# Attention phase: vector and GpSimd follow-up work (softmax normalisation, low-half splits, output sums) is queued and issued one merged step later

A Trainium2 kernel in Tile, reviewed for correctness before it was run.

## The reference

~~~python
import math
import numpy as np
import jax
import jax.numpy as jnp
from jax import lax
D_MODEL = 1024
BATCH = 1
SEQ = 512
DEPTH = 2
N_A_LAYERS = DEPTH // 2
N_B_LAYERS = DEPTH - N_A_LAYERS
DN_ALPHA = (2.0 * DEPTH) ** 0.25
DN_BETA = (8.0 * DEPTH) ** -0.25
LN_EPS = 1e-5
FFN_DIM = int(math.ceil(8 * D_MODEL / 3 / 256)) * 256
SGU_HIDDEN = 4 * D_MODEL
SGU_HALF = SGU_HIDDEN // 2
SGU_GROUPS = 8
SGU_GROUP_DIM = SGU_HALF // SGU_GROUPS
SGU_CHUNK = 128
N_HEADS = 16
N_KV_GROUPS = 4
HEADS_PER_GROUP = N_HEADS // N_KV_GROUPS
HEAD_DIM = D_MODEL // N_HEADS
CMP_LEN = 32
CMP_STRIDE = 16
PHI_HIDDEN = 256
SEL_LEN = 64
SEL_TOP_N = 8
N_LOCAL_BLOCKS = 2
WINDOW = 512
NSA_Q_BLOCK = 32
N_KV_SLOTS = 6
REL_BUCKETS = 32
REL_MAX_DIST = 128
NEG = -1e30
kernel_name = 'yoco_gmlp_nsa_macaron_deepnorm'
def layer_norm(x, g, b):
    xf = x.astype(jnp.float32)
    mu = jnp.mean(xf, axis=-1, keepdims=True)
    var = jnp.mean(jnp.square(xf - mu), axis=-1, keepdims=True)
    y = (xf - mu) * lax.rsqrt(var + LN_EPS)
    return (y * g.astype(jnp.float32) + b.astype(jnp.float32)).astype(x.dtype)
def post_norm(x, sub, g, b):
    return layer_norm(DN_ALPHA * x + sub, g, b)
def swiglu(x, w1, w3, w2):
    return (jax.nn.silu(x @ w1) * (x @ w3)) @ w2
def rel_bucket(dist):
    n = jnp.maximum(dist, 0)
    max_exact = REL_BUCKETS // 2
    nf = jnp.maximum(n, 1).astype(jnp.float32)
    large = max_exact + (jnp.log(nf / max_exact) / math.log(REL_MAX_DIST / max_exact)
                         * (REL_BUCKETS - max_exact)).astype(jnp.int32)
    return jnp.where(n < max_exact, n, jnp.minimum(large, REL_BUCKETS - 1))
def chunked_sgu_mixer(x, w_in, ln_g, ln_b, w_s, b_s, w_out):
    B, S, _ = x.shape
    z = jax.nn.gelu(x @ w_in, approximate=False)
    u, v = jnp.split(z, 2, axis=-1)
    v = layer_norm(v, ln_g, ln_b)
    n_chunks = S // SGU_CHUNK
    v = v.reshape(B, n_chunks, SGU_CHUNK, SGU_GROUPS, SGU_GROUP_DIM)
    causal = jnp.tril(jnp.ones((SGU_CHUNK, SGU_CHUNK), dtype=bool))
    w = jnp.where(causal[None], w_s, jnp.zeros_like(w_s))
    mixed = jnp.einsum('gts,bnsgc->bntgc', w, v) + b_s.T[None, None, :, :, None]
    return (u * mixed.reshape(B, S, SGU_HALF)) @ w_out
def compress(kv, pe, w1, b1, w2):
    B, S, G, Dh = kv.shape
    n_sub = CMP_LEN // CMP_STRIDE
    n_chunks = S // CMP_STRIDE
    n_cmp = n_chunks - n_sub + 1
    chunks = kv.reshape(B, n_chunks, CMP_STRIDE, G, Dh)
    blocks = jnp.concatenate([chunks[:, i:i + n_cmp] for i in range(n_sub)], axis=2)
    blocks = blocks + pe[None, None, :, None, :]
    flat = blocks.transpose(0, 1, 3, 2, 4).reshape(B, n_cmp, G, CMP_LEN * Dh)
    return jax.nn.gelu(flat @ w1 + b1, approximate=False) @ w2
def nsa_shared_kv(h, kv_w, cmp_pe, cmp_w1, cmp_b1, cmp_w2):
    B, S, _ = h.shape
    kv = (h @ kv_w).reshape(B, S, N_KV_SLOTS, N_KV_GROUPS, HEAD_DIM)
    k_cmp = compress(kv[:, :, 0], cmp_pe[0], cmp_w1[0], cmp_b1[0], cmp_w2[0])
    v_cmp = compress(kv[:, :, 1], cmp_pe[1], cmp_w1[1], cmp_b1[1], cmp_w2[1])
    n_sel = S // SEL_LEN
    k_sel = kv[:, :, 2].reshape(B, n_sel, SEL_LEN, N_KV_GROUPS, HEAD_DIM).transpose(0, 3, 1, 2, 4)
    v_sel = kv[:, :, 3].reshape(B, n_sel, SEL_LEN, N_KV_GROUPS, HEAD_DIM).transpose(0, 3, 1, 2, 4)
    pad = ((0, 0), (WINDOW, 0), (0, 0), (0, 0))
    k_win = jnp.pad(kv[:, :, 4], pad)
    v_win = jnp.pad(kv[:, :, 5], pad)
    return (k_cmp, v_cmp, k_sel, v_sel, k_win, v_win)
def masked_softmax(s, mask):
    p = jax.nn.softmax(jnp.where(mask, s, NEG), axis=-1)
    return jnp.where(mask, p, 0.0)
def cmp_to_sel_overlap(n_cmp, n_sel):
    i = np.arange(n_cmp)[:, None]
    j = np.arange(n_sel)[None, :]
    ov = (i * CMP_STRIDE < (j + 1) * SEL_LEN) & (i * CMP_STRIDE + CMP_LEN > j * SEL_LEN)
    return ov.astype(np.float32)
def nsa_mixer(h, shared, w_qg, w_o, rel_table):
    k_cmp, v_cmp, k_sel, v_sel, k_win, v_win = shared
    B, S, _ = h.shape
    G, HG, Dh, QB = N_KV_GROUPS, HEADS_PER_GROUP, HEAD_DIM, NSA_Q_BLOCK
    qg = h @ w_qg
    q = qg[..., :N_HEADS * Dh].reshape(B, S, G, HG, Dh) * (Dh ** -0.5)
    gates = jax.nn.sigmoid(qg[..., N_HEADS * Dh:]).reshape(B, S, G, HG, 3)
    n_qb = S // QB
    n_cmp = k_cmp.shape[1]
    n_sel = k_sel.shape[2]
    n_top = min(SEL_TOP_N, n_sel)
    overlap = jnp.asarray(cmp_to_sel_overlap(n_cmp, n_sel))
    cmp_end = jnp.arange(n_cmp, dtype=jnp.int32) * CMP_STRIDE + (CMP_LEN - 1)
    sel_ids = jnp.arange(n_sel, dtype=jnp.int32)
    b_idx = jnp.arange(B)[:, None, None]
    g_idx = jnp.arange(G)[None, :, None]
    g_idx4 = jnp.arange(G)[None, :, None, None]
    tbl_g = rel_table.reshape(REL_BUCKETS, G, HG)
    def head_bias(dist):
        return rel_table[rel_bucket(dist)].reshape(dist.shape + (G, HG)).transpose(2, 3, 0, 1).astype(jnp.float32)
    def block(args):
        q_b, g_b, q0 = args
        t = q0 + jnp.arange(QB, dtype=jnp.int32)
        dist_c = t[:, None] - cmp_end[None, :]
        mask_c = dist_c >= 0
        s_c = jnp.einsum('bqghd,bngd->bghqn', q_b, k_cmp).astype(jnp.float32) + head_bias(dist_c)
        p_c = masked_softmax(s_c, mask_c)
        o_c = jnp.einsum('bghqn,bngd->bqghd', p_c.astype(v_cmp.dtype), v_cmp)
        imp = jnp.einsum('bghqn,nj->bgqj', p_c, overlap)
        cur = t // SEL_LEN
        valid = sel_ids[None, :] <= cur[:, None]
        forced = valid & ((sel_ids[None, :] == 0) | (sel_ids[None, :] > cur[:, None] - N_LOCAL_BLOCKS))
        imp = jnp.where(forced, -NEG, jnp.where(valid, imp, NEG))
        _, idx = lax.top_k(imp, n_top)
        flat = idx.reshape(B, G, QB * n_top)
        k_g = k_sel[b_idx, g_idx, flat].reshape(B, G, QB, n_top * SEL_LEN, Dh)
        v_g = v_sel[b_idx, g_idx, flat].reshape(B, G, QB, n_top * SEL_LEN, Dh)
        pos = (idx[..., None] * SEL_LEN + jnp.arange(SEL_LEN, dtype=jnp.int32)).reshape(B, G, QB, n_top * SEL_LEN)
        dist_s = t[None, None, :, None] - pos
        mask_s = (dist_s >= 0)[:, :, None]
        bias_s = tbl_g[rel_bucket(dist_s), g_idx4].transpose(0, 1, 4, 2, 3).astype(jnp.float32)
        s_s = jnp.einsum('bqghd,bgqkd->bghqk', q_b, k_g).astype(jnp.float32) + bias_s
        p_s = masked_softmax(s_s, mask_s)
        o_s = jnp.einsum('bghqk,bgqkd->bqghd', p_s.astype(v_g.dtype), v_g)
        k_w = lax.dynamic_slice_in_dim(k_win, q0, WINDOW + QB, axis=1)
        v_w = lax.dynamic_slice_in_dim(v_win, q0, WINDOW + QB, axis=1)
        pos_w = q0 - WINDOW + jnp.arange(WINDOW + QB, dtype=jnp.int32)
        dist_w = t[:, None] - pos_w[None, :]
        mask_w = (dist_w >= 0) & (dist_w < WINDOW) & (pos_w[None, :] >= 0)
        s_w = jnp.einsum('bqghd,bkgd->bghqk', q_b, k_w).astype(jnp.float32) + head_bias(dist_w)
        p_w = masked_softmax(s_w, mask_w)
        o_w = jnp.einsum('bghqk,bkgd->bqghd', p_w.astype(v_w.dtype), v_w)
        return g_b[..., 0:1] * o_c + g_b[..., 1:2] * o_s + g_b[..., 2:3] * o_w
    q_blocks = q.reshape(B, n_qb, QB, G, HG, Dh).swapaxes(0, 1)
    g_blocks = gates.reshape(B, n_qb, QB, G, HG, 3).swapaxes(0, 1)
    starts = jnp.arange(n_qb, dtype=jnp.int32) * QB
    out = lax.map(block, (q_blocks, g_blocks, starts))
    out = out.swapaxes(0, 1).reshape(B, S, N_HEADS * Dh)
    return out @ w_o
def setup_inputs(seed: int = 0) -> dict:
    key = jax.random.key(seed)
    ks = jax.random.split(key, 24)
    f32 = jnp.float32
    def nrm(k, shape, scale):
        return jax.random.normal(k, shape, f32) * scale
    kv_scale = jnp.array([1.0, DN_BETA, 1.0, DN_BETA, 1.0, DN_BETA], f32)[None, :, None]
    kv_w = (nrm(ks[13], (D_MODEL, N_KV_SLOTS, N_KV_GROUPS * HEAD_DIM), D_MODEL ** -0.5) * kv_scale)
    return {
        'x': nrm(ks[0], (BATCH, SEQ, D_MODEL), 1.0),
        'rel_table': nrm(ks[1], (REL_BUCKETS, N_HEADS), 0.5),
        'ln_g': 1.0 + nrm(ks[2], (DEPTH, 3, D_MODEL), 0.05),
        'ln_b': nrm(ks[3], (DEPTH, 3, D_MODEL), 0.02),
        'ffn_w1': nrm(ks[4], (DEPTH, 2, D_MODEL, FFN_DIM), D_MODEL ** -0.5),
        'ffn_w3': nrm(ks[5], (DEPTH, 2, D_MODEL, FFN_DIM), D_MODEL ** -0.5),
        'ffn_w2': nrm(ks[6], (DEPTH, 2, FFN_DIM, D_MODEL), DN_BETA * FFN_DIM ** -0.5),
        'sgu_w_in': nrm(ks[7], (N_A_LAYERS, D_MODEL, SGU_HIDDEN), D_MODEL ** -0.5),
        'sgu_ln_g': 1.0 + nrm(ks[8], (N_A_LAYERS, SGU_HALF), 0.05),
        'sgu_ln_b': nrm(ks[9], (N_A_LAYERS, SGU_HALF), 0.02),
        'sgu_w_s': nrm(ks[10], (N_A_LAYERS, SGU_GROUPS, SGU_CHUNK, SGU_CHUNK), 0.05),
        'sgu_b_s': 1.0 + nrm(ks[11], (N_A_LAYERS, SGU_GROUPS, SGU_CHUNK), 0.05),
        'sgu_w_out': nrm(ks[12], (N_A_LAYERS, SGU_HALF, D_MODEL), DN_BETA * SGU_HALF ** -0.5),
        'kv_w': kv_w.reshape(D_MODEL, N_KV_SLOTS * N_KV_GROUPS * HEAD_DIM),
        'cmp_pe': nrm(ks[14], (2, CMP_LEN, HEAD_DIM), 0.5),
        'cmp_w1': nrm(ks[15], (2, CMP_LEN * HEAD_DIM, PHI_HIDDEN), (CMP_LEN * HEAD_DIM) ** -0.5),
        'cmp_b1': nrm(ks[16], (2, PHI_HIDDEN), 0.02),
        'cmp_w2': nrm(ks[17], (2, PHI_HIDDEN, HEAD_DIM), PHI_HIDDEN ** -0.5),
        'nsa_w_qg': nrm(ks[18], (N_B_LAYERS, D_MODEL, N_HEADS * HEAD_DIM + 3 * N_HEADS), D_MODEL ** -0.5),
        'nsa_w_o': nrm(ks[19], (N_B_LAYERS, N_HEADS * HEAD_DIM, D_MODEL), DN_BETA * (N_HEADS * HEAD_DIM) ** -0.5),
    }
def reference(x, rel_table, ln_g, ln_b, ffn_w1, ffn_w3, ffn_w2, sgu_w_in, sgu_ln_g, sgu_ln_b, sgu_w_s,
              sgu_b_s, sgu_w_out, kv_w, cmp_pe, cmp_w1, cmp_b1, cmp_w2, nsa_w_qg, nsa_w_o):
    h = x
    shared = None
    for layer in range(DEPTH):
        if layer == N_A_LAYERS:
            shared = nsa_shared_kv(h, kv_w, cmp_pe, cmp_w1, cmp_b1, cmp_w2)
        h = post_norm(h, 0.5 * swiglu(h, ffn_w1[layer, 0], ffn_w3[layer, 0], ffn_w2[layer, 0]),
                      ln_g[layer, 0], ln_b[layer, 0])
        if layer < N_A_LAYERS:
            a = layer
            mix = chunked_sgu_mixer(h, sgu_w_in[a], sgu_ln_g[a], sgu_ln_b[a], sgu_w_s[a], sgu_b_s[a], sgu_w_out[a])
        else:
            bl = layer - N_A_LAYERS
            mix = nsa_mixer(h, shared, nsa_w_qg[bl], nsa_w_o[bl], rel_table)
        h = post_norm(h, mix, ln_g[layer, 1], ln_b[layer, 1])
        h = post_norm(h, 0.5 * swiglu(h, ffn_w1[layer, 1], ffn_w3[layer, 1], ffn_w2[layer, 1]),
                      ln_g[layer, 2], ln_b[layer, 2])
    return h
_drawn_inputs = setup_inputs
def setup_inputs(seed=0):
    import zlib
    import numpy as np
    out = dict(_drawn_inputs(seed))
    spreads = {}
    factors = {'rel_table': 4.711,
     'sgu_ln_g': 21.43,
     'sgu_ln_b': 51.509,
     'sgu_b_s': 5.0,
     'cmp_b1': 24.036}
    for name, (base, spread) in spreads.items():
        noise = np.random.default_rng([zlib.crc32(name.encode()), seed]).standard_normal(out[name].shape)
        drawn = base * np.exp(spread * noise) if base else spread * noise
        out[name] = jnp.asarray(drawn.astype(out[name].dtype))
    for name, factor in factors.items():
        out[name] = (out[name] * factor).astype(out[name].dtype)
    return out
~~~

## The kernel before

This version passed the check below.

Parts that the change does not touch are left out, as marked.

~~~python
import itertools
import math
from contextlib import ExitStack
import concourse.bass as bass
import concourse.tile as tile
from concourse import mybir
from concourse.masks import make_identity
from concourse._compat import with_exitstack
F32 = mybir.dt.float32
F32R = mybir.dt.float32r
AF = mybir.ActivationFunctionType
ALU = mybir.AluOpType
PSUM = bass.MemoryType.PSUM
DRAM = bass.MemoryType.DRAM
P = 128
S = 512
D = 1024
NT = S // P
KD = D // P
FFN = 2816
NF = FFN // P
SGU_HALF = 2048
NSG = SGU_HALF // P
HEADS = 16
GROUPS = 4
HG = 4
DH = 64
NCMP = 31
PHI = 256
ALPHA = (2.0 * 2) ** 0.25
EPS = 1e-5
EPS_RES = EPS / (ALPHA * ALPHA)
NEG = -1e30
NREV = 640
NB = 5
NRAW = 3
NSUM = 4
NSLAB = 24
NPLAIN = 2
TAIL = 4
NLOC = 2
WARM = 10
LAG = 4
ORDER = ((0, 1, 3, 2), (0, 1, 3, 2), (0, 1, 3, 2), (0, 1, 2, 3))
FILL0 = (3, 3, 3, 3, 2, 2, 0, 0)
FILL = (2, 2, 2, 2, 2, 2, 2, 2)
TAGS = ("AA", "AA", "BB", "CD")
TURN = "BBD"
NK = 1
NU = 4
# ... lines 51 to 68 left out
):
    nc = tc.nc
    pool = lambda name, bufs, **kw: ctx.enter_context(tc.tile_pool(name=name, bufs=bufs, **kw))
# ... lines 72 to 77 left out
    def bank(tag, name):
        return psum.tile([P, 512], F32, tag=tag, name=name, bufs={"A": 4, "B": 2, "C": 1, "D": 1}[tag])
    ident = const.tile([P, P], F32, name="ident")
    make_identity(nc, ident)
    half_neg = const.tile([P, 1], F32, name="half_neg")
    nc.vector.memset(half_neg, -0.5)
    x_sb = const.tile([P, NT, D], F32, name="x_sb")
    xhi = const.tile([P, 4, 4, 256], F32R, name="xhi")
    xlo = const.tile([P, 4, 4, 256], F32R, name="xlo")
    def slab(name):
        return slabs.tile([P, S], F32, tag="slab", name=name, bufs=NSLAB)
    def feat_rows(x, k, c0=0, c1=S):
# ... lines 90 to 93 left out
        return x[:, kb + 2 * j, k % 4, c0 - 256 * j:c1 - 256 * j]
    def split(hi, lo, src, sub=nc.vector):
        nc.scalar.activation(hi, src, AF.Copy)
        sub.tensor_tensor(lo, src, hi.bitcast(F32), op=ALU.subtract)
    class Stream:
# ... lines 99 to 127 left out
        def load(self, n=None):
            while self.loaded < (n or len(self.loads)):
# ... lines 130 to 134 left out
                if kind == 2:
                    raw = self.sums_pool.tile([P, 1024], F32, tag="sum", name=f"raw{i}", bufs=NSUM)
                else:
                    raw = stream.tile([P, 1024], F32, tag=f"raw{kind}", name=f"raw{i}", bufs=NRAW)
# ... lines 139 to 187 left out
        def new_sums(self):
            return [self.sums_pool.tile([P, 1024], F32, tag="sum", name=f"sum{n}", bufs=NSUM) for n in (31, 24)]
        def pump(self, n=NB):
            while self.cut < len(self.jobs) and (self.cut in self.local or self.ring < n):
# ... lines 192 to 198 left out
                hi = src.tile([P, 1024], F32R, tag="whi", name=f"whi{i}", bufs=bufs)
                lo = src.tile([P, 1024], F32R, tag="wlo", name=f"wlo{i}", bufs=bufs)
# ... lines 201 to 245 left out
    def rstd_of(var, eps):
        ve = small.tile([P, 1], F32, tag="ve", name="ve")
        nc.vector.tensor_scalar(ve, var, eps, None, op0=ALU.add)
        rs = small.tile([P, 1], F32, tag="rs", name="rs")
# ... lines 250 to 259 left out
    def ln_tile(t, acc, c, gb, last, keep):
        st = small.tile([P, 2, 6], F32, tag="st", name="st")
# ... lines 262 to 266 left out
        mv = small.tile([P, 2], F32, tag="mv", name="mv")
# ... lines 268 to 280 left out
        for h in range(2):
# ... lines 282 to 288 left out
            if keep:
                x = slab(f"xf{t}{h}")
                nc.scalar.activation(x, pt, AF.Copy)
                kept[b, t % 2] = x.rearrange("p (k m) -> p k m", k=4)
    def down(n, rows, c, src, own=None, last=False, keep=False):
        acc = [[bank(TAGS[t][h], f"acc{t}{h}") for h in range(2)] for t in range(NT)]
        def step(t, j, a, w, halves=(0, 1)):
# ... lines 296 to 327 left out
    def split_rows(pool, tiles, first):
        def rows(j):
            if j == 0:
                hi, lo = first
            else:
                hi = pool.tile([P, S], F32R, tag="shi", name="shi", bufs=TAIL + 2)
                lo = pool.tile([P, S], F32R, tag="slo", name="slo", bufs=TAIL + 2)
# ... lines 335 to 350 left out
    def combos(x, fp, own=False, later=False):
        new = lambda n: [fp.tile([P, 4, 256], F32R, tag=f"x{n}{h}", name=f"x{n}{h}", bufs=1) for h in ("hi", "lo")]
# ... lines 353 to 378 left out
    def double(x, out):
        first = [ws.take() for _ in range(2)]
        s24 = [ws.take() for _ in range(2)]
        half = lambda u, h: [a[:, h * 512:(h + 1) * 512].rearrange("p (k m) -> p k m", k=4) for a in u]
        pp = [bank("A", f"p{s}")[:, :256] for s in range(2)]
        qq = [bank("B", f"q{s}")[:, :256] for s in range(2)]
# ... lines 385 to 392 left out
        for s in range(2):
            product(pp[s], half(first[s], 0), x["b11"], True)
            nc.scalar.activation(tmp[s][0], pp[s], AF.Copy)
        for s in range(2):
            product(qq[s], half(first[s], 1), x["b21"], True)
            nc.vector.tensor_tensor(tmp[s][0], tmp[s][0], qq[s], op=ALU.add)
        ws.free(2)
        s31 = [ws.take() for _ in range(2)]
        for s in range(2):
            product(pp[s], half(s24[s], 0), x["t2"], False)
            nc.scalar.activation(tmp[s][1], pp[s], AF.Copy)
        for s in range(2):
            product(rr[s], half(s31[s], 1), x["t1"], True)
            nc.scalar.activation(tmp[s][2], rr[s], AF.Copy)
        for s in range(2):
            product(pp[s], half(s31[s], 0), x["t3"], False)
            nc.vector.tensor_tensor(tmp[s][2], tmp[s][2], pp[s], op=ALU.add)
            second_half[s]()
        ws.free(2)
        last = ws.take()
        for s in range(2):
            product(rr[s], half(s24[s], 1), x["b22"], False)
            nc.vector.tensor_tensor(tmp[s][1], tmp[s][1], rr[s], op=ALU.add)
        ws.free(2)
        for s in range(2):
# ... lines 418 to 420 left out
    def blocks_of(t1, t2, t3):
        blk = lambda b: (xhi[:, b], xlo[:, b])
        return dict(b11=blk(0), b21=blk(1), b22=blk(3), t1=t1, t2=t2, t3=t3, t4=blk(2))
    def ffn(idx, last=False, first=False, keep=False):
        hts = []
        def gate(f, pa, pb):
            h = slab(f"h{f}")
            nc.scalar.activation(h, pa, AF.Silu)
            nc.vector.tensor_tensor(h, h, pb, op=ALU.mult)
            hts.append(h)
        with tc.tile_pool(name=f"up{idx}", bufs=2, reuse_waits="tile") as fp:
            ws.sums_pool = fp
            ws.spare.append(ws.new_sums())
            if not first:
                pss = halves("pab")
                x32 = lambda b, e: kept.pop((b, e))
                t1, t2, t3, t4 = combos(x32, fp)
                gate(0, pss[0], pss[1])
                gate(1, pss[2], pss[3])
            else:
                x32 = lambda b, e: xf[:, 4 * (b % 2):4 * (b % 2) + 4, 256 * (b // 2) + e * P:256 * (b // 2) + e * P + P]
                pss = [bank(tag, "pab") for tag in "AACD"]
                for k in range(KD):
                    if k % 2 == 0:
                        w = [a.rearrange("p (k f m) -> p k f m", k=2, f=4) for a in ws.take()]
                    for f in range(4):
                        out = pss[f].rearrange("p (j n) -> p j n", j=2)
                        xk = feat_rows(xhi, k), feat_rows(xlo, k)
                        for i, (st, mv) in enumerate(((0, 0), (0, 1), (1, 0))):
                            nc.tensor.matmul(out, w[st][:, k % 2, f, :], xk[mv], start=k == 0 and i == 0,
# ... lines 451 to 463 left out
            def gated(_):
                tmp = fp.tile([P, 768], F32, tag="tmp", name="tmp", bufs=4)
                h = slab(f"h{len(hts)}")
                hts.append(h)
                def first_half(ps):
                    nc.scalar.activation(h[:, :256], ps, AF.Silu, scale=-1.0)
                    nc.vector.tensor_tensor(h, h, tmp[:, :512], op=ALU.mult)
                return (tmp[:, :512], tmp[:, 512:],
                        lambda: nc.scalar.activation(h[:, 256:], tmp[:, 512:], AF.Silu, scale=-1.0), first_half)
            while len(hts) < NF:
                double(x, gated)
                if first and len(hts) == 4:
                    for t in range(NT):
                        nc.sync.dma_start(x_sb[:, t, :], x_tok[t])
            ws.sums_pool = None
        with tc.tile_pool(name=f"dn{idx}", bufs=2, reuse_waits="tile") as fp:
            down(NF, split_rows(fp, hts, early_row(hts[0])), 0.5 / ALPHA, lnp[idx], fp, last, keep)
    def sgu(idx):
        us = [None] * NSG
        with tc.tile_pool(name="sgu", bufs=2, reuse_waits="tile") as sp:
            ws.sums_pool = sp
            for j, ps in enumerate(halves("pu")):
                us[j] = slab(f"u{j}")
                nc.scalar.activation(us[j], ps, AF.Gelu)
            t1, t2, t3, t4 = combos(lambda b, e: kept.pop((b, e)), sp, True)
            wst = sp.tile([P, 8, P], F32, tag="wst", name="wst", bufs=1)
            nc.sync.dma_start(wst, w_s)
            for g in range(8):
                nc.gpsimd.affine_select(wst[:, g, :], wst[:, g, :], pattern=[[1, P]], compare_op=ALU.is_ge,
                                        fill=0.0, base=0, channel_multiplier=-1)
            bst = sp.tile([P, 8, P], F32, tag="bst", name="bst", bufs=1)
            nc.sync.dma_start(bst, bass.AP(tensor=b_s.tensor, offset=b_s.offset, ap=[[0, P], [1, 8 * P]]))
            gb = sp.tile([P, 2, NSG], F32, tag="gb", name="gbf", bufs=1)
# ... lines 497 to 499 left out
            stats = sp.tile([P, NT, 4, 6], F32, tag="stats", name="stats", bufs=1)
            v = [[None] * NT for _ in range(4)]
            mvs = []
            def product(ps, b, start):
# ... lines 504 to 518 left out
            def plus(c, t, ps):
                nc.vector.tensor_tensor(v[c][t], v[c][t], ps, op=ALU.add)
            for c in (0, 2):
                pp = [bank("A", "pv") for _ in range(2)]
# ... lines 523 to 525 left out
                for e in range(2):
                    nc.scalar.activation(new(c, e), pp[e], AF.Copy)
                product(qq, x["b21"], True)
                for e in range(2):
# ... lines 530 to 532 left out
                for e in range(2):
                    nc.scalar.activation(new(c, 2 + e), pp[e], AF.Copy)
                product(rr, x["t1"], True)
                for e in range(2):
                    nc.scalar.activation(new(c + 1, 2 + e), rr[e], AF.Copy)
                product(pp, x["t3"], False)
                for e in range(2):
# ... lines 540 to 549 left out
            ones = small.tile([P, P], F32, tag="ones", name="ones", bufs=1)
            nc.vector.memset(ones, 1.0)
            rw = [slab(f"rw{h}").rearrange("p (g t) -> p g t", g=4) for h in range(2)]
            for h in range(2):
                ps = bank("B", "prw")
                nc.tensor.matmul(ps, ones, wst[:, 4 * h:4 * h + 4, :].rearrange("p g t -> p (g t)"), start=True,
                                 stop=True)
                nc.scalar.activation(rw[h], ps.rearrange("p (g t) -> p g t", g=4), AF.Copy)
            for t in range(NT):
                mv = small.tile([P, 2], F32, tag="mvv", name="mvv", bufs=NT)
                nc.vector.bn_aggr(mv, stats[:, t, :, :])
                rs = rstd_of(mv[:, 1:2], EPS)
                nb = small.tile([P, 1], F32, tag="nb", name="nb", bufs=NT)
                nc.vector.scalar_tensor_tensor(nb, mv[:, 0:1], -1.0, rs, op0=ALU.mult, op1=ALU.mult)
                mvs.append((rs, nb))
            def normal(c):
                for t in range(NT):
                    nc.scalar.activation(v[c][t], v[c][t], AF.Identity, scale=mvs[t][0], bias=mvs[t][1])
            def mixed(j, m):
# ... lines 569 to 573 left out
                b = sp.tile([P, P], F32, tag="b", name="b")
                nc.vector.scalar_tensor_tensor(b, rw[g // 4][:, g % 4, :], gb[:, 1, j:j + 1], bst[:, g, :],
                                               op0=ALU.mult, op1=ALU.add)
                nc.vector.scalar_tensor_tensor(m.rearrange("p (n t) -> p n t", n=NT),
                                               ps.rearrange("p (n t) -> p n t", n=NT), gb[:, 0, j:j + 1],
                                               b.unsqueeze(1).to_broadcast([P, NT, P]), op0=ALU.mult, op1=ALU.add)
                return m
            def mix(j):
                m = mixed(j, sp.tile([P, S], F32, tag="m", name="m", bufs=1))
                nc.vector.tensor_tensor(us[j], us[j], m, op=ALU.mult)
            def plain(j):
                ps = bank("A", "pu")
# ... lines 586 to 589 left out
            def pair(j):
                def out(s):
                    a, b = us[j + 2 * s], us[j + 2 * s + 1] = slab(f"u{j + 2 * s}"), slab(f"u{j + 2 * s + 1}")
                    def first_half(ps):
                        nc.scalar.activation(b[:, :256], ps, AF.Gelu, scale=-1.0)
                        nc.scalar.activation(a, a, AF.Gelu)
                    return a, b[:, 256:], lambda: nc.scalar.activation(b[:, 256:], b[:, 256:], AF.Gelu,
                                                                       scale=-1.0), first_half
                double(x, out)
            normal(0)
            plain(4)
            plain(5)
            for j in range(4):
                mix(j)
            normal(1)
            pair(6)
            for j in range(4, 8):
                mix(j)
            normal(2)
            pair(10)
            normal(3)
            for j in range(8, NSG - 2):
                mix(j)
            first = early_row(us[0])
            ms = [mixed(j, slab("m")) for j in range(NSG - 2, NSG)]
            for j, m in zip(range(NSG - 2, NSG), ms):
                plain(j)
                nc.vector.tensor_tensor(us[j], us[j], m, op=ALU.mult)
            ws.sums_pool = None
        with tc.tile_pool(name="dnsgu", bufs=2, reuse_waits="tile") as sp:
            down(NSG, split_rows(sp, us, first), 1.0 / ALPHA, lnp[idx], sp, keep=True)
    v_dr = dram.tile([P, NT, 1024], F32, name="v_dr")
    k_dr = dram.tile([2, 2, 2, P, S], F32, name="k_dr")
    rev_dr = dram.tile([HEADS, NREV], F32, name="rev_dr")
    skew_dr = [dram.tile([P, NREV], F32, name=f"skew_dr{h}") for h in range(HEADS)]
    kc, vc = [], []
    def rel_bias(kp):
        rl = small.tile([32, HEADS], F32, tag="rl", name="rl", bufs=1)
        nc.sync.dma_start(rl, rel)
        oh = kp.tile([P, D], F32, tag="cw", name="oh", bufs=4)
# ... lines 630 to 632 left out
        rv = kp.tile([P, D], F32, tag="cw", name="rv", bufs=4)
# ... lines 634 to 640 left out
    def shared_kv():
        kvc = pool("kvc", 1)
        kc.extend(kvc.tile([P, GROUPS, 32], F32R, name=f"kc{i}") for i in range(2))
        vc.append(kvc.tile([P, GROUPS, 2, DH], F32R, name="vc"))
        with tc.tile_pool(name="kv", bufs=2, reuse_waits="tile") as kp:
            pe = kp.tile([P, 2, 2, 16], F32, tag="pe", name="pe", bufs=1)
            nc.sync.dma_start(pe, cmp_pe)
            b1 = kp.tile([P, 2, 2], F32, tag="b1", name="b1", bufs=1)
            nc.sync.dma_start(b1, cmp_b1)
            w2 = kp.tile([P, 2, 2, P], F32, tag="w2", name="w2", bufs=1)
# ... lines 651 to 653 left out
            for t in range(NT):
                ps = bank("A", "pv")
                tokmajor(ps, us, t)
                vv = kp.tile([P, 8, 2, DH], F32R, tag="vv", name="vv")
                split(vv[:, :, 0, :], vv[:, :, 1, :], ps.rearrange("p (c d) -> p c d", c=8))
                nc.sync.dma_start(v_dr[:, t, :], vv.rearrange("p c h d -> p (c h d)").bitcast(F32))
            ws.free(4)
            rel_bias(kp)
            fls = []
            for kv in range(2):
                fl = kp.tile([P, 16, GROUPS, NCMP], F32, tag="fl", name="fl")
                fls.append(fl)
                for gp in range(2):
                    ps = bank("A", "pc")
                    feat(ps, ws.take())
                    ws.free()
                    for e in range(2):
                        r = slice(e * DH, e * DH + DH)
                        for par in range(2):
                            src = ps[r, :].rearrange("p (n j b) -> p b j n", j=8, b=2)[:, par]
                            o = slice(par * DH, par * DH + DH)
                            for jh in range(2):
                                nc.vector.tensor_tensor(
                                    fl[o, 8 * jh:8 * jh + 8, 2 * gp + e, :], src[:, :, jh:jh + NCMP],
                                    pe[r, kv, par, 8 * jh:8 * jh + 8].unsqueeze(2).to_broadcast([DH, 8, NCMP]),
                                    op=ALU.add)
            for br in range(2):
                for gp in range(2):
# ... lines 682 to 684 left out
                    hi = kp.tile([P, 512], F32R, tag="hi", name="khi")
                    lo = kp.tile([P, 512], F32R, tag="lo", name="klo")
                    split(hi, lo, ps)
                    nc.sync.dma_start(k_dr[br, gp, 0], hi.bitcast(F32))
                    nc.sync.dma_start(k_dr[br, gp, 1], lo.bitcast(F32))
            NC4 = GROUPS * NCMP
            for kv in range(2):
                flat = fls[kv].rearrange("p j g n -> p j (g n)")
                pss = [bank("B", "ph"), bank("B", "ph")]
                for q in range(4):
                    cw = kp.tile([P, D], F32, tag="cw", name="cw", bufs=4)
# ... lines 696 to 702 left out
                for m in range(2):
                    hd = kp.tile([P, NC4], F32, tag="hd", name="hd", bufs=4)
                    nc.scalar.activation(hd, pss[m][:, :NC4], AF.Gelu, bias=b1[:, kv, m:m + 1])
                    hid.append(hd)
                ps = bank("C", "pc2")
                if kv == 0:
                    for m in range(2):
                        nc.tensor.matmul(ps[:, :NC4], w2[:, 0, m, :], hid[m], start=m == 0, stop=m == 1)
                    pv = ps[:, :NC4].rearrange("p (g n) -> p g n", g=GROUPS)
                    for d, c in ((slice(0, NCMP), slice(0, NCMP)), (slice(NCMP, 32), slice(NCMP - 1, NCMP))):
                        split(kc[0][:, :, d], kc[1][:, :, d], pv[:, :, c])
                else:
                    for g in range(GROUPS):
                        for m in range(2):
                            nc.tensor.matmul(ps[:NCMP, g * DH:(g + 1) * DH], hid[m][:, g * NCMP:(g + 1) * NCMP],
                                             w2[:, 1, m, 0:DH], start=m == 0, stop=m == 1)
                    split(vc[0][:NCMP, :, 0, :], vc[0][:NCMP, :, 1, :],
                          ps[:NCMP, :GROUPS * DH].rearrange("p (g d) -> p g d", g=GROUPS))
    def nsa(idx):
        with tc.tile_pool(name="nsa", bufs=2, reuse_waits="tile") as ap:
            qs = [None] * HEADS
            def queries(j, ps):
                for e in range(2):
                    r, o = slice(e * DH, e * DH + DH), slice(DH - e * DH, P - e * DH)
                    q = ap.tile([P, S], F32R, tag="qs", name=f"qs{2 * j + e}", bufs=8)
                    nc.scalar.activation(q[r, :], ps[r, :], AF.Copy, scale=DH ** -0.5)
                    nc.vector.scalar_tensor_tensor(q[o, :], ps[r, :], DH ** -0.5, q[r, :].bitcast(F32),
                                                   op0=ALU.mult, op1=ALU.subtract)
                    qs[2 * j + e] = q
            us = [ws.take() for _ in range(3)]
# ... lines 733 to 737 left out
            gt = slab("gt")
            nc.scalar.activation(gt, pss[0], AF.Copy)
            pg = bank("B", "pgt")
            for t in range(NT):
                nc.tensor.transpose(pg[:, t * P:(t + 1) * P], gt[:, t * P:(t + 1) * P], ident)
            gates = ap.tile([P, 3, HEADS, NT], F32, tag="gates", name="gates", bufs=1)
            nc.scalar.activation(gates.rearrange("p b h t -> p t h b"),
                                 pg.rearrange("p (t c) -> p t c", t=NT)[:, :, :3 * HEADS]
                                 .rearrange("p t (h b) -> p t h b", b=3), AF.Exp, scale=-1.0)
            nc.vector.tensor_scalar(gates, gates, 1.0, 1.0e37, op0=ALU.add, op1=ALU.min)
            nc.vector.reciprocal(gates, gates)
            nc.gpsimd.affine_select(gates[:, 0, :, 0], gates[:, 0, :, 0], pattern=[[0, HEADS]],
                                    compare_op=ALU.is_ge, fill=0.0, base=-31, channel_multiplier=1)
            queries(0, pss[1])
            queries(1, pss[2])
            env = {}
            def load_group(g):
                gp, r0 = g // 2, (g % 2) * DH
                ks, vt, ub = [], [], []
                for hh in range(HG):
                    u = ap.tile([P, S], F32, tag=f"u{hh}", name=f"u{hh}", bufs=1) if hh < 2 else slab("u")
                    sk = skew_dr[g * HG + hh][:, :]
                    nc.sync.dma_start(u, bass.AP(tensor=sk.tensor, offset=sk.offset + P - 1,
                                                 ap=[[NREV - 1, P], [1, S]]))
                    ub.append(u)
                for br in range(2):
                    kk = []
                    for hl in range(2):
                        k = ap.tile([P, 32 * (1 - br) + S], F32R, tag=f"k{br}{hl}", name=f"k{br}{hl}", bufs=NK)
                        if br == 0:
                            nc.gpsimd.tensor_copy(k[:, :32], kc[hl][:, g, :].bitcast(F32))
                        for half in range(2):
                            nc.sync.dma_start(k[half * DH:half * DH + DH, 32 * (1 - br):].bitcast(F32),
                                              k_dr[br, gp, hl, r0:r0 + DH, :])
                        kk.append(k)
                    ks.append(kk)
                    v = ap.tile([P, NT, P], F32R, tag=f"v{br}", name=f"v{br}", bufs=1)
                    c0 = (br * GROUPS + g) * P
                    nc.sync.dma_start(v.bitcast(F32), v_dr[:, :, c0:c0 + P])
                    vt.append(v)
                env[g] = ks, vt, ub
            def stats():
                return (small.tile([P, HG], F32, tag="mn", name="mn"), small.tile([P, HG], F32, tag="sm", name="sm"))
            def inverse(sm):
                rc = small.tile([P, HG], F32, tag="rc", name="rc")
                nc.vector.reciprocal(rc, sm)
                return rc
            def score(g, qt, br, store):
                ks, vt, ub = env[g]
                qc = slice(qt * P, (qt + 1) * P)
                nk, ni = (qt + 1) * P, 8 * qt + 7
                j0 = 384 - P * qt + 31
                cmp = br == 1
                joint = cmp and 32 + nk <= S
                c0 = 32 if cmp else 0
                mn, sm = stats()
                per = S // nk
                pr, shared = [], []
                if cmp:
                    mnc, smc = stats()
                    pc = ap.tile([P, HG, 32], F32, tag="pc", name="pc", bufs=3)
                    if not joint:
                        psc = bank("A", "psc")
                def head(hh):
                    q = qs[g * HG + hh]
                    ps = bank("A", "pss")
                    for i in range(2):
                        k = ks[br - 1][i]
                        if joint:
                            nc.tensor.matmul(ps[:, :32 + nk], q[:, qc], k[:, :32 + nk], start=i == 0, stop=i == 1)
                        else:
                            nc.tensor.matmul(ps[:, :nk], q[:, qc], k[:, c0:c0 + nk], start=i == 0, stop=i == 1)
                            if cmp:
                                nc.tensor.matmul(psc[:, hh * 32:hh * 32 + 32], q[:, qc], k[:, :32],
                                                 start=i == 0, stop=i == 1)
                    if hh % per == 0:
                        shared.append(slab("p"))
                    p = shared[-1][:, hh % per * nk:(hh % per + 1) * nk]
                    m0 = 32 if joint else 0
                    nc.vector.tensor_tensor_reduce(
                        out=p[:, :nk], in0=ps[:, m0:m0 + nk], in1=ub[hh][:, S - nk:S], op0=ALU.add, op1=ALU.min,
                        scale=-1.0, scalar=3.0e38, accum_out=mn[:, hh:hh + 1])
                    nc.scalar.activation(p[:, :nk], p[:, :nk], AF.Exp, bias=mn[:, hh:hh + 1], scale=-1.0,
                                         accum_out=sm[:, hh:hh + 1])
                    pr.append(p)
                    if cmp:
                        src = ps[:, :ni] if joint else psc[:, hh * 32:hh * 32 + ni]
                        nc.vector.tensor_tensor_reduce(
                            out=pc[:, hh, :ni], in0=src, in1=ub[hh][:, j0:j0 + 16 * (ni - 1) + 1:16], op0=ALU.add,
                            op1=ALU.min, scale=-1.0, scalar=3.0e38, accum_out=mnc[:, hh:hh + 1])
                    if hh < HG - 1:
                        return
                    rc = inverse(sm)
                    for i in range(HG):
                        h = g * HG + i
                        nc.gpsimd.tensor_scalar(pr[i][:, :nk], pr[i][:, :nk], rc[:, i:i + 1],
                                                gates[:, br, h, qt:qt + 1], op0=ALU.mult, op1=ALU.mult)
                    if cmp:
                        nc.gpsimd.tensor_tensor(pc[:, :, :ni], pc[:, :, :ni],
                                                mnc.unsqueeze(2).to_broadcast([P, HG, ni]), op=ALU.subtract)
                        nc.scalar.activation(pc[:, :, :ni], pc[:, :, :ni], AF.Exp, scale=-1.0)
                        nc.vector.tensor_reduce(smc, pc[:, :, :ni], axis=mybir.AxisListType.X, op=ALU.add)
                        rc = inverse(smc)
                        sc = small.tile([P, HG], F32, tag="sc", name="sc")
                        nc.gpsimd.tensor_tensor(sc, rc, gates[:, 0, g * HG:(g + 1) * HG, qt], op=ALU.mult)
                        nc.gpsimd.tensor_tensor(pc[:, :, :ni], pc[:, :, :ni],
                                                sc.unsqueeze(2).to_broadcast([P, HG, ni]), op=ALU.mult)
                    store[g, qt, br] = pr, pc if cmp else None
                return [lambda hh=hh: head(hh) for hh in range(HG)]
            po_of = {}
            turns = itertools.cycle(TURN)
            outs = []
            def o_rows(x, g, qt):
                b, k, c = g // 2 + 2 * (qt // 2), 2 * (g % 2), (qt % 2) * P
                return x[:, b, k:k + 2, c:c + P]
            def flush(g, qt):
                po = po_of.pop((g, qt))
                qc = slice(qt * P, (qt + 1) * P)
                ol = slab("ol")[:DH, :]
                nc.scalar.activation(ol, po[DH:P, :], AF.Copy)
                o = ap.tile([P, 2, P], F32, tag="o", name="o", bufs=13)
                view = lambda a: a.rearrange("p (j e q) -> p j e q", j=2, e=2)
                for e in range(2):
                    nc.vector.tensor_tensor(o[e * DH:e * DH + DH], view(po[0:DH, :])[:, :, e, :],
                                            view(ol)[:, :, e, :], op=ALU.add)
                outs.append((g, qt, o))
                if g == GROUPS - 1:
                    for g_, qc_, o_ in outs:
                        split(o_rows(xhi, g_, qc_), o_rows(xlo, g_, qc_), o_, nc.gpsimd)
                    outs.clear()
            def value(g, qt, br, store):
                if br == 1:
                    po_of[g, qt] = bank("C", "po")
                po = po_of[g, qt]
                pr, pc = store.pop((g, qt, br))
                ni = 8 * qt + 7
                pts = {}
                def turn(kb):
                    n = ni if kb < 0 else P
                    pt = bank(next(turns), "pt")
                    for hh in range(HG):
                        src = pc[:, hh, :n] if kb < 0 else pr[hh][:, kb * P:(kb + 1) * P]
                        nc.tensor.transpose(pt[:n, hh * P:(hh + 1) * P], src, ident)
                    th = ap.tile([P, S], F32R, tag="th", name="th")
                    tl = ap.tile([P, S], F32R, tag="tl", name="tl")
                    split(th[:n, :], tl[:n, :], pt[:n, :])
                    pts[kb] = th[:n, :], tl[:n, :]
                def add(kb):
                    first, last = br == 1 and kb < 0, br == 2 and kb == qt
                    th, tl = pts.pop(kb)
                    v = vc[0][:ni, g].rearrange("p h d -> p (h d)") if kb < 0 else env[g][1][br - 1][:, kb, :]
                    nc.tensor.matmul(po, v, th, start=first, stop=False)
                    nc.tensor.matmul(po, v, tl, start=False, stop=last)
                    if last:
                        flush(g, qt)
                lo = -1 if br == 1 else 0
                steps = [lambda: turn(lo)]
                steps += [lambda kb=kb: (turn(kb), add(kb - 1)) for kb in range(lo + 1, qt + 1)]
                steps.append(lambda: add(qt))
                return steps
            def fill(j):
                hold = {}
                def step(k):
                    if k == 0:
                        hold["ps"], hold["w"] = bank("A", "pq"), ws.take()
                    hi, lo = (w.rearrange("p (k m) -> p k m", k=KD) for w in hold["w"])
                    three(hold["ps"].rearrange("p (j n) -> p j n", j=2),
                          [((hi[:, k, :], lo[:, k, :]), (feat_rows(xhi, k), feat_rows(xlo, k)))],
                          k == 0, k == KD - 1)
                    if k == KD - 1:
                        ws.free()
                        queries(j, hold["ps"])
                return [lambda k=k: step(k) for k in range(KD)]
            def merge(*lists):
                order = sorted(((i + 0.5) / len(l), li, i) for li, l in enumerate(lists) for i in range(len(l)))
                for _, li, i in order:
                    lists[li][i]()
            blocks = [(g, qt, br) for g in range(GROUPS) for qt in ORDER[g] for br in (1, 2)]
            store = {}
            filler = {}
            for g in range(GROUPS - 1):
                steps = fill(2 * g + 2) + fill(2 * g + 3)
                at = 0
                for i in range(8):
                    n = (FILL0 if g == 0 else FILL)[i]
                    filler[8 * g + i] = steps[at:at + n]
                    at += n
            load_group(0)
            for i in range(len(blocks) + LAG):
                lists = []
                if i < len(blocks):
                    lists.append(score(*blocks[i], store))
                if i >= LAG:
                    lists.append(value(*blocks[i - LAG], store))
                if filler.get(i):
                    lists.append(filler[i])
                merge(*lists)
                if i % 8 == 3 and i // 8 < GROUPS - 1:
                    load_group(i // 8 + 1)
            rows = lambda j: lambda t: tuple(feat_rows(x, j, t * P, (t + 1) * P) for x in (xhi, xlo))
            down(KD, rows, 1.0 / ALPHA, lnp[idx], keep=True)
    xf = x_sb.rearrange("p t (e c) -> p (t e) c", e=2)
    zero = slab("zero").bitcast(mybir.dt.bfloat16)[:, :S]
    nc.vector.memset(zero, 0.0)
    idle = bank("D", "idle")
    for _ in range(WARM):
        nc.tensor.matmul(idle, zero[:, :P], zero, start=True, stop=True)
    plan_ffn()
    plan_sgu()
    plan_ffn()
    ws.plan(12)
    plan_ffn()
    ws.plan(9 + KD)
    plan_ffn()
    assert ws.unit == wall.shape[0]
    ws.load(4)
    def split_x(k):
        hi, lo, src = feat_rows(xhi, k), feat_rows(xlo, k), xf[:, k, :].rearrange("p (j n) -> p j n", j=2)
        if k:
            split(hi, lo, src)
        else:
            nc.vector.tensor_copy(hi, src)
            nc.vector.tensor_tensor(lo, src, hi.bitcast(F32), op=ALU.subtract)
    for k in range(KD):
        sl = slice(k % 2 * 512, k % 2 * 512 + 512)
        if k == 0:
            nc.scalar.dma_start(xf[:, k, :], x_feat[k])
        nc.sync.dma_start(ws.raws[k // 2][:, sl], wall[k // 2][:, sl])
        if k:
            nc.sync.dma_start(xf[:, k, :], x_feat[k])
# ... lines 968 to 984 left out
def _layout(i):
# ... lines 986 to 1024 left out
    return dict(
# ... lines 1026 to 1035 left out
        cmp_w2=np.concatenate([i["cmp_w2"]] * 2, 2).reshape(2, 2, P, P).transpose(0, 2, 1, 3),
        cmp_pe=np.concatenate([i["cmp_pe"].reshape(2, 16, 2, DH).transpose(3, 0, 2, 1)] * 2, 0),
        cmp_b1=i["cmp_b1"].reshape(2, 2, P).transpose(2, 0, 1),
    )
def kernel(**inputs):
# ... lines 1041 to 1045 left out
    for name, a in _layout({k: np.asarray(v) for k, v in inputs.items()}).items():
        a = np.ascontiguousarray(a)
        arrays[f"in_{name}_dram"] = a
        args.append(nc.dram_tensor(f"in_{name}_dram", a.shape, mybir.dt.from_np(a.dtype), kind="ExternalInput").ap())
    args.append(nc.dram_tensor("out_0_dram", (NT, P, D), F32, kind="ExternalOutput").ap())
# ... lines 1051 to 1055 left out
~~~

## The change

In the attention phase the kernel interleaves score, value and query-projection steps through `merge`. The change moves work that waits on another engine (the softmax normalisation, the compressed-branch normalisation, the low half of the transposed probabilities and the final output sum) out of the step that produces its inputs and into a `deferred` list. `merge` issues the queued work after the following step, so the in-order vector, scalar and GpSimd queues have something ready to run while the producer finishes. A drain loop after the last block empties the list before the output projection reads `xhi` and `xlo`.

~~~diff
--- before.py
+++ after.py
@@ -826,25 +826,32 @@
                             out=pc[:, hh, :ni], in0=src, in1=ub[hh][:, j0:j0 + 16 * (ni - 1) + 1:16], op0=ALU.add,
                             op1=ALU.min, scale=-1.0, scalar=3.0e38, accum_out=mnc[:, hh:hh + 1])
                     if hh < HG - 1:
                         return
+                    if cmp:
+                        nc.gpsimd.tensor_tensor(pc[:, :, :ni], pc[:, :, :ni],
+                                                mnc.unsqueeze(2).to_broadcast([P, HG, ni]), op=ALU.subtract)
+                    defer(normal)
+                    store[g, qt, br] = pr, pc if cmp else None
+                def normal():
                     rc = inverse(sm)
                     for i in range(HG):
                         h = g * HG + i
                         nc.gpsimd.tensor_scalar(pr[i][:, :nk], pr[i][:, :nk], rc[:, i:i + 1],
                                                 gates[:, br, h, qt:qt + 1], op0=ALU.mult, op1=ALU.mult)
                     if cmp:
-                        nc.gpsimd.tensor_tensor(pc[:, :, :ni], pc[:, :, :ni],
-                                                mnc.unsqueeze(2).to_broadcast([P, HG, ni]), op=ALU.subtract)
                         nc.scalar.activation(pc[:, :, :ni], pc[:, :, :ni], AF.Exp, scale=-1.0)
-                        nc.vector.tensor_reduce(smc, pc[:, :, :ni], axis=mybir.AxisListType.X, op=ALU.add)
-                        rc = inverse(smc)
-                        sc = small.tile([P, HG], F32, tag="sc", name="sc")
-                        nc.gpsimd.tensor_tensor(sc, rc, gates[:, 0, g * HG:(g + 1) * HG, qt], op=ALU.mult)
-                        nc.gpsimd.tensor_tensor(pc[:, :, :ni], pc[:, :, :ni],
-                                                sc.unsqueeze(2).to_broadcast([P, HG, ni]), op=ALU.mult)
-                    store[g, qt, br] = pr, pc if cmp else None
+                        defer(normal_cmp)
+                def normal_cmp():
+                    nc.vector.tensor_reduce(smc, pc[:, :, :ni], axis=mybir.AxisListType.X, op=ALU.add)
+                    rc = inverse(smc)
+                    sc = small.tile([P, HG], F32, tag="sc", name="sc")
+                    nc.gpsimd.tensor_tensor(sc, rc, gates[:, 0, g * HG:(g + 1) * HG, qt], op=ALU.mult)
+                    nc.gpsimd.tensor_tensor(pc[:, :, :ni], pc[:, :, :ni],
+                                            sc.unsqueeze(2).to_broadcast([P, HG, ni]), op=ALU.mult)
                 return [lambda hh=hh: head(hh) for hh in range(HG)]
+            deferred = []
+            defer = deferred.append
             po_of = {}
             turns = itertools.cycle(TURN)
             outs = []
             def o_rows(x, g, qt):
@@ -856,16 +863,18 @@
                 ol = slab("ol")[:DH, :]
                 nc.scalar.activation(ol, po[DH:P, :], AF.Copy)
                 o = ap.tile([P, 2, P], F32, tag="o", name="o", bufs=13)
                 view = lambda a: a.rearrange("p (j e q) -> p j e q", j=2, e=2)
-                for e in range(2):
-                    nc.vector.tensor_tensor(o[e * DH:e * DH + DH], view(po[0:DH, :])[:, :, e, :],
-                                            view(ol)[:, :, e, :], op=ALU.add)
-                outs.append((g, qt, o))
-                if g == GROUPS - 1:
-                    for g_, qc_, o_ in outs:
-                        split(o_rows(xhi, g_, qc_), o_rows(xlo, g_, qc_), o_, nc.gpsimd)
-                    outs.clear()
+                def total():
+                    for e in range(2):
+                        nc.vector.tensor_tensor(o[e * DH:e * DH + DH], view(po[0:DH, :])[:, :, e, :],
+                                                view(ol)[:, :, e, :], op=ALU.add)
+                    outs.append((g, qt, o))
+                    if g == GROUPS - 1:
+                        for g_, qc_, o_ in outs:
+                            split(o_rows(xhi, g_, qc_), o_rows(xlo, g_, qc_), o_, nc.gpsimd)
+                        outs.clear()
+                defer(total)
             def value(g, qt, br, store):
                 if br == 1:
                     po_of[g, qt] = bank("C", "po")
                 po = po_of[g, qt]
@@ -879,9 +888,11 @@
                         src = pc[:, hh, :n] if kb < 0 else pr[hh][:, kb * P:(kb + 1) * P]
                         nc.tensor.transpose(pt[:n, hh * P:(hh + 1) * P], src, ident)
                     th = ap.tile([P, S], F32R, tag="th", name="th")
                     tl = ap.tile([P, S], F32R, tag="tl", name="tl")
-                    split(th[:n, :], tl[:n, :], pt[:n, :])
+                    nc.scalar.activation(th[:n, :], pt[:n, :], AF.Copy)
+                    defer(lambda: nc.vector.tensor_tensor(tl[:n, :], pt[:n, :], th[:n, :].bitcast(F32),
+                                                          op=ALU.subtract))
                     pts[kb] = th[:n, :], tl[:n, :]
                 def add(kb):
                     first, last = br == 1 and kb < 0, br == 2 and kb == qt
                     th, tl = pts.pop(kb)
@@ -910,9 +921,13 @@
                 return [lambda k=k: step(k) for k in range(KD)]
             def merge(*lists):
                 order = sorted(((i + 0.5) / len(l), li, i) for li, l in enumerate(lists) for i in range(len(l)))
                 for _, li, i in order:
+                    due = deferred[:]
+                    deferred.clear()
                     lists[li][i]()
+                    for f in due:
+                        f()
             blocks = [(g, qt, br) for g in range(GROUPS) for qt in ORDER[g] for br in (1, 2)]
             store = {}
             filler = {}
             for g in range(GROUPS - 1):
@@ -933,8 +948,10 @@
                     lists.append(filler[i])
                 merge(*lists)
                 if i % 8 == 3 and i // 8 < GROUPS - 1:
                     load_group(i // 8 + 1)
+            while deferred:
+                deferred.pop(0)()
             rows = lambda j: lambda t: tuple(feat_rows(x, j, t * P, (t + 1) * P) for x in (xhi, xlo))
             down(KD, rows, 1.0 / ALPHA, lnp[idx], keep=True)
     xf = x_sb.rearrange("p t (e c) -> p (t e) c", e=2)
     zero = slab("zero").bitcast(mybir.dt.bfloat16)[:, :S]
~~~

## The check

The check is the build for the chip, then a run in the instruction-level simulator with its race detector on. The run must end, and the outputs must be finite and agree with the reference within bounds. The ways it can end:

A. it passes
B. a data race: two accesses to the same memory (SBUF, PSUM or DRAM) that nothing orders, a PSUM bank conflict among them
C. a semaphore race: a wait that different increments can meet, or an increment or clear that is not ordered with a wait and can change what the wait sees
D. deadlock or hang: instructions wait on each other for ever, whether the build finds the cycle, the simulator stops, or the run times out
E. NaN or inf turns up in an output or on the way
F. wrong values: finite, but they differ from the reference by more than the check allows
G. a read of memory that was never written or still holds another tile's data, or an access out of bounds
H. the build refuses the kernel: no space, an operand or instruction that the hardware rules do not allow, or a check of the builder such as low-precision accumulation
I. the chip stops the program with an error

## The review, before the run

The rule that matters is in `merge`: `due = deferred[:]`, `deferred.clear()`, `lists[li][i]()`, then `for f in due: f()`. Work deferred in step n is issued after the whole body of step n+1. Dependencies are taken from the order in which the code issues accesses, so every consumer must sit at step n+2 or later.

**`tl`, the low half of the transposed probabilities (least trust).**
- Writer: the deferred `nc.vector.tensor_tensor(tl[:n, :], pt[:n, :], th...)`.
- Reader: `nc.tensor.matmul(po, v, tl, ...)` in `add(kb)`.
- The value steps are `turn(lo)`, then `(turn(kb), add(kb - 1))`, then `add(qt)`. So `add(kb)` is in the very next value step after `turn(kb)`. This is safe only if `merge` places another list's step between the two.

Positions are `(i + 0.5) / len(l)`. Score has 4 steps, at .125, .375, .625 and .875.
- i = 4 to 7 have value lists of 3, 2, 4 and 3 steps. Some score or filler step always falls between two value steps (score wins the ties at length 4). Safe.
- Five value steps (.1, .3, .5, .7, .9) alternate with score. Safe.
- i = 8 is block (0, 3, 1), with qt = 3, br = 1 and `lo = -1`, giving six value steps at .083, .25, .417, .583, .75 and .917. The filler has two steps, at .25 and .75.
- Nothing lies between .417 and .583, so `(turn(1), add(0))` is followed directly by `(turn(2), add(1))`.
- `add(1)` then issues its matmul on `tl` of block 1 while that subtraction is still in `due`. The read precedes the tile's first write.

The tail is worse. For i = 32 to 35 there is no score, and filler keys end at 23. The value list is alone, with 5, 4, 6 and 5 steps, and every `add` comes before its subtraction.

No ordering can repair this. The write is issued after the read, so at most it is made to wait for the read. The `tl` tag has two buffers, already used by earlier turns by i = 8. The matmul therefore reads a slot whose bytes belong to an older `tl`, which the simulator refuses. The build might instead object to a tile used before its first write, or stall on its slot.

**`th`.** Its scalar copy is still issued inside `turn`, before `add`. Safe.

**`pt` banks.** `TURN = "BBD"` uses three banks. The late subtraction runs at most one turn later and the next turn uses another bank. Safe.

**`po`, one C bank.** `total` reads `po` after the step that follows `flush`. The next `po` is first written by `add(-1)`, in the second value step of the next br = 1 block. In the tail this is v0, `total`, v1. Safe.

**Softmax normalisation.** `normal` runs one step after head 3 and `normal_cmp` one step after that. The consuming `value` is `LAG = 4` blocks later, so `pr` and `pc` are scaled before they are transposed. Moving the `mnc` subtraction into the last head keeps it before the `Exp`. Safe.

**`sm` and `smc`.** The next block's `sm` may be first written before `inverse(sm)`, and `smc` after both. Two slots are enough in that order. Safe if the omitted pool has at least two.

**Closures.** `th`, `tl`, `pt` and `n` are locals of each `turn` call, and `po`, `ol` and `o` of each `flush`. No late-binding error.

**`load_group`.** It replaces `u`, `k` and `v` tiles; no deferred function reads them. Safe.

**Final drain.** `while deferred: deferred.pop(0)()` precedes `down`, so the last `xhi`/`xlo` split is issued in time. Safe.

**Numerics.** The arithmetic is unchanged apart from the order of `tl`.

Chances: A 2%, B 2%, C 0%, D 7%, E 3%, F 4%, G 70%, H 12%, I 0%.

Forecast: G

## The result

The version read memory that it had not written, or went out of bounds.

~~~text
RuntimeError: Attempt to read data for sbuf tensor tl_14794 (id: 1903) accessed memory that's potentially conflicting with
  - tl_14700 (line 891, id: 1883)
  - tl_14751 (line 891, id: 1897)
~~~

## The repair

A later version passed the same check. Against the failing version:

~~~diff
--- before.py
+++ after.py
@@ -843,20 +843,23 @@
                         defer(normal_cmp)
                 def normal_cmp():
                     nc.vector.tensor_reduce(smc, pc[:, :, :ni], axis=mybir.AxisListType.X, op=ALU.add)
                     rc = inverse(smc)
                     sc = small.tile([P, HG], F32, tag="sc", name="sc")
                     nc.gpsimd.tensor_tensor(sc, rc, gates[:, 0, g * HG:(g + 1) * HG, qt], op=ALU.mult)
                     nc.gpsimd.tensor_tensor(pc[:, :, :ni], pc[:, :, :ni],
                                             sc.unsqueeze(2).to_broadcast([P, HG, ni]), op=ALU.mult)
                 return [lambda hh=hh: head(hh) for hh in range(HG)]
-            deferred = []
+            deferred, due = [], []
             defer = deferred.append
+            def settle():
+                while due:
+                    due.pop(0)()
             po_of = {}
             turns = itertools.cycle(TURN)
             outs = []
             def o_rows(x, g, qt):
                 b, k, c = g // 2 + 2 * (qt // 2), 2 * (g % 2), (qt % 2) * P
                 return x[:, b, k:k + 2, c:c + P]
             def flush(g, qt):
                 po = po_of.pop((g, qt))
                 qc = slice(qt * P, (qt + 1) * P)
@@ -897,42 +900,41 @@
                     first, last = br == 1 and kb < 0, br == 2 and kb == qt
                     th, tl = pts.pop(kb)
                     v = vc[0][:ni, g].rearrange("p h d -> p (h d)") if kb < 0 else env[g][1][br - 1][:, kb, :]
                     nc.tensor.matmul(po, v, th, start=first, stop=False)
                     nc.tensor.matmul(po, v, tl, start=False, stop=last)
                     if last:
                         flush(g, qt)
                 lo = -1 if br == 1 else 0
                 steps = [lambda: turn(lo)]
-                steps += [lambda kb=kb: (turn(kb), add(kb - 1)) for kb in range(lo + 1, qt + 1)]
-                steps.append(lambda: add(qt))
+                steps += [lambda kb=kb: (turn(kb), settle(), add(kb - 1)) for kb in range(lo + 1, qt + 1)]
+                steps.append(lambda: (settle(), add(qt)))
                 return steps
             def fill(j):
                 hold = {}
                 def step(k):
                     if k == 0:
                         hold["ps"], hold["w"] = bank("A", "pq"), ws.take()
                     hi, lo = (w.rearrange("p (k m) -> p k m", k=KD) for w in hold["w"])
                     three(hold["ps"].rearrange("p (j n) -> p j n", j=2),
                           [((hi[:, k, :], lo[:, k, :]), (feat_rows(xhi, k), feat_rows(xlo, k)))],
                           k == 0, k == KD - 1)
                     if k == KD - 1:
                         ws.free()
                         queries(j, hold["ps"])
                 return [lambda k=k: step(k) for k in range(KD)]
             def merge(*lists):
                 order = sorted(((i + 0.5) / len(l), li, i) for li, l in enumerate(lists) for i in range(len(l)))
                 for _, li, i in order:
-                    due = deferred[:]
+                    due.extend(deferred)
                     deferred.clear()
                     lists[li][i]()
-                    for f in due:
-                        f()
+                    settle()
             blocks = [(g, qt, br) for g in range(GROUPS) for qt in ORDER[g] for br in (1, 2)]
             store = {}
             filler = {}
             for g in range(GROUPS - 1):
                 steps = fill(2 * g + 2) + fill(2 * g + 3)
                 at = 0
                 for i in range(8):
                     n = (FILL0 if g == 0 else FILL)[i]
                     filler[8 * g + i] = steps[at:at + n]
~~~

## Which parts matter

Each of these was run through the same check:

- only the part of the repair at lines 852 to 854 (from `deferred = []`) of the failing version: read memory that it had not written, or went out of bounds, as before
- the repair without its part at lines 906 to 907 (from `steps += [lambda kb=kb: (turn(kb), add(kb - 1)) for kb in range(lo + 1`) of the failing version: read memory that it had not written, or went out of bounds, as before
- the repair without its part at lines 925 to 929 (from `due = deferred[:]`) of the failing version: read memory that it had not written, or went out of bounds, as before

## Why

The fault lies in three places of the code, the first two made by the change and the third older, that work together only when a step of another list happens to fall between two value steps.

- `turn` no longer writes the low half. It queues the write with `defer(lambda: nc.vector.tensor_tensor(tl[:n, :], pt[:n, :], th[:n, :].bitcast(F32), ...))`.
- `merge` copies the queue with `due = deferred[:]`, runs `lists[li][i]()`, and only then runs `for f in due: f()`. Work queued in merged step n is therefore issued after the whole body of step n+1.
- `add(kb)`, which issues `nc.tensor.matmul(po, v, tl, start=False, stop=last)`, sits in the value step directly after the one with `turn(kb)`.

The write precedes the read only if a score or filler step falls between those two value steps. `merge` sorts on `(i + 0.5) / len(l)`.

At i = 4 to 7 the value lists have 3, 2, 4 and 3 steps, and something always falls between. At i = 8 the value block is (0, 3, 1), with six steps at .083, .25, .417, .583, .75 and .917. Score stands at .125, .375, .625 and .875, and the two filler steps at .25 and .75.

Nothing separates .417, which is `(turn(1), add(0))`, from .583, which is `(turn(2), add(1))`. So `add(1)` issues its read of `tl` for kb = 1 while the subtraction still waits in `due`. At i = 32 to 35 the value list is alone, and every `add` there precedes its subtraction.

The tile read had not been written. The pool `ap` has `bufs=2`, and the `tl` tag sets no count of its own, so two slots exist. The message names a `tl` tile as the one read and two other `tl` tiles from line 891 as possible owners of the memory. Counted from the hunk header, line 891 is `tl = ap.tile(...)`. Older owners fit a tag with two slots that earlier turns had already used.

The repair makes `due` a list shared by `merge` and the value steps, and adds `settle()`, which empties it. `merge` now moves the queue into `due` before it calls the step. The value steps become `(turn(kb), settle(), add(kb - 1))` and `(settle(), add(qt))`.

When no step falls between, the subtraction queued in the earlier value step is in `due` and `settle()` issues it before `add(kb - 1)`; when one does, it was issued at the end of that step. The one that `turn(kb)` has just queued stays in `deferred`. The write now always precedes the read in code order, however the lists interleave, so this cures the order and does not merely quiet the check.

The runs decide which parts count.

- The new definitions alone (852 to 854) fail as before, because nothing calls `settle`.
- The repair without the calls at 906 to 907 fails, because `due` is still emptied only after the step.
- The repair without the `merge` part at 925 to 929 fails, because `merge` keeps its own local `due`. The shared list stays empty and `settle()` does nothing.

Both use sites are needed. By the code both also need the definitions; the repair without them was not run. No part of the repair is idle.

The evidence does not tie `tl_14794` to a particular trip. The step at i = 8 is the first place in code order where the read comes first, but the tool's tile numbers do not prove that it stopped there. The runs also do not isolate the other deferred work (`normal`, `normal_cmp`, `total`). The repaired version keeps it deferred and passes.

## On a chip

Yes, if the program were run as issued: the matmul would take whatever bytes `tl`'s memory held, most likely an older low half, and add a wrong correction to `po`, because the right value is issued only afterwards and nothing makes the matmul wait for a later write. This rests on the order of the code; no chip run is shown, and which slot the unwritten tile would have read is not settled.

## The review in hindsight

The review was right about both the cause and the letter. The deciding step was to turn `merge` into a rule, "every consumer must sit at step n+2 or later", and then to work out the sort positions with numbers instead of assuming that the lists alternate.

The early trips, i = 4 to 7, are all safe, and so are the lists of five steps that run beside score. The list of six at i = 8 is the first to put two value steps side by side. The review found that pair at .417 and .583 and backed it with the tail, where the value list runs alone.

Its prediction that the matmul "reads a slot whose bytes belong to an older `tl`" matches the tool's message, which names two other `tl` tiles. Its clearance of the other deferred work agrees with the repaired version, which leaves that work deferred and passes. No real flaw stands out.

## What to carry to other kernels

When a change postpones a write into a queue that is drained on a schedule, compute for each consumer whether the drain comes before it in the order in which the code issues instructions. A write issued after its read is not made a dependency of that read. Check every shape of the interleaving, above all the longest list and the tail where one list runs alone, because the first trips may be separated only by chance. Drain the queue immediately before the consumer instead of relying on an unrelated step falling in between.
